# A change to a kernel

A Trainium2 kernel in Tile. Each change is traced through the code before it is run; then its result is given, and at the end why.

## The inputs

From the reference program:

~~~python
D_MODEL = 1024
BATCH = 1
SEQ = 512
DEPTH = 1
N_META = 16
EPS = 1e-6
DA_HEADS = 4
DA_HEAD_DIM = 64
DA_V_DIM = 2 * DA_HEAD_DIM
DA_WIDTH = DA_HEADS * DA_V_DIM
ROPE_THETA = 500000.0
ROPE_DIM = DA_HEAD_DIM // 4
Q_BLOCK = 128
GLA_HEADS = 4
GLA_DK = 64
GLA_DV = 128
GLA_WIDTH = GLA_HEADS * GLA_DV
GLA_GATE_RANK = 16
GLA_TAU = 16.0
GLA_CHUNK = 64
MIX_WIDTH = DA_WIDTH + GLA_WIDTH
IN_SIZES = (DA_HEADS * 2 * DA_HEAD_DIM, DA_HEADS * 2 * DA_HEAD_DIM, DA_WIDTH, GLA_HEADS * GLA_DK, GLA_HEADS * GLA_DK, GLA_WIDTH, GLA_WIDTH, GLA_GATE_RANK, GLA_GATE_RANK)
IN_WIDTH = sum(IN_SIZES)
PEER_HEADS = 8
PEER_NKEYS = 128
PEER_EXPERTS = PEER_NKEYS * PEER_NKEYS
PEER_KEY_DIM = 128
PEER_TOPK = 16
PEER_BLOCK = 256
POOL_WINDOWS = (2, 4, 8, 16)
N_POOL_GROUPS = 4
D_POOL = D_MODEL // 2
POOL_GROUP = D_POOL // N_POOL_GROUPS
N_HEADS = 8
D_LAT = D_MODEL // 8
N_IDX_HEADS = 8
D_IDX = 32
INDEX_SCALE = (N_IDX_HEADS ** -0.5) * (D_IDX ** -0.5)
ATTN_SCALE = D_LAT ** -0.5
def setup_inputs(seed=0):
    out = dict(first_inputs(seed))
    for name, value in second_inputs(seed + 1).items():
        if name != "x":
            out[name + "_2"] = value
    return out
def setup_inputs(seed=0):
    import zlib
    import numpy as np
    out = dict(_drawn_inputs(seed))
    spreads = {}
    factors = {'gla_norm_w': 2.697, 'b_gate_2': 8.0, 'kv_norm_g_2': 3.579}
    for name, (base, spread) in spreads.items():
        noise = np.random.default_rng([zlib.crc32(name.encode()), seed]).standard_normal(out[name].shape)
        drawn = base * np.exp(spread * noise) if base else spread * noise
        out[name] = jnp.asarray(drawn.astype(out[name].dtype))
    for name, factor in factors.items():
        out[name] = (out[name] * factor).astype(out[name].dtype)
    return out
~~~

## The kernel

This version passes the check below. Parts that the changes do not touch are left out, as marked.

~~~python
from contextlib import ExitStack, contextmanager
import numpy as np
import concourse.bass as bass
import concourse.tile as tile
from concourse import mybir
F32 = mybir.dt.float32
F32R = mybir.dt.float32r
I32 = mybir.dt.int32
U32 = mybir.dt.uint32
BF16 = mybir.dt.bfloat16
F16 = mybir.dt.float16
AF = mybir.ActivationFunctionType
ALU = mybir.AluOpType
AX = mybir.AxisListType
P = 128
D = 1024
S = 512
M = 16
T = S + M
# ... lines 20 to 25 stand in the diff
DA_H, DA_D, DA_V = 4, 64, 128
GLA_SUB = 32
NSUB = P // GLA_SUB
TAU = 16.0
PH, PK, PTOP = 8, 128, 16
ND = 3
ASIDE = (2, 3)
TAIL = (2, 0, 1)
GT = 32
GI = 4
GN = 8
GSCALE = 4096.0
UB = 3
# ... lines 39 to 79 left out
def row_broadcast(ap, n):
    return bass.AP(tensor=ap.tensor, offset=ap.offset, ap=[[0, P], [1, n]])
class Weights:
    def __init__(self, tc, chunks, ahead=2):
        self.tc = tc
        self.nc = tc.nc
        self.chunks = chunks
        self.raw = {}
        self.parts = {}
        self.n_dma = 0
        self.n_split = 0
        self.i = 0
        self.limit = 0
# ... lines 93 to 102 stand in the diff
    def dma(self, upto):
        while self.n_dma < min(upto, self.limit):
            name, nk, ncol, srcs = self.chunks[self.n_dma]
            t = self.raw_pool.tile([P, CW], F32, name="wraw", tag="wraw")
            v = t[:, 0:nk * ncol].rearrange("p (k c) -> p k c", k=nk)
            for k0, n, c0, nc_, src in srcs:
                self.nc.sync.dma_start(out=v[:, k0:k0 + n, c0:c0 + nc_], in_=src)
            self.raw[self.n_dma] = t
            self.n_dma += 1
    def split(self, upto):
        while self.n_split < min(upto, self.limit):
            i = self.n_split
            self.dma(i + 1)
            name, nk, ncol, srcs = self.chunks[i]
            n = nk * ncol
            raw = self.raw.pop(i)
            hi = self.hi_pool.tile([P, CW], F32R, name="whi", tag="whi")
            lo = self.lo_pool.tile([P, CW], F32R, name="wlo", tag="wlo")
            self.nc.scalar.copy(hi[:, 0:n], raw[:, 0:n])
            self.nc.vector.tensor_tensor(out=lo[:, 0:n], in0=raw[:, 0:n], in1=hi[:, 0:n].bitcast(F32), op=ALU.subtract)
            self.parts[i] = tuple(x[:, 0:n].rearrange("p (k c) -> p k c", k=nk) for x in (hi, lo))
            self.n_split += 1
    def next(self, name):
# ... lines 126 to 128 left out
        self.split(i + 1)
        self.dma(i + self.ahead + 1)
        self.split(i + 2)
# ... lines 132 to 134 left out
def cols(w, c0, n, k0=0, nk=None):
    nk = nk or w.shape[0] // P
    return w[k0 * P:(k0 + nk) * P, c0:c0 + n].rearrange("(k p) c -> p k c", p=P)
class Kernel:
    def __init__(self, ctx, tc, a, chunks):
        self.ctx, self.tc, self.nc, self.a = ctx, tc, tc.nc, a
        nc = self.nc
        self.const = ctx.enter_context(tc.tile_pool(name="const", bufs=1, reuse_waits="tile"))
        self.small = ctx.enter_context(tc.tile_pool(name="small", bufs=4, reuse_waits="tile"))
        self.xT = ctx.enter_context(tc.tile_pool(name="xT", bufs=1, reuse_waits="tile"))
        self.hold = ctx.enter_context(tc.tile_pool(name="hold", bufs=1, reuse_waits="tile"))
        self.ws = Weights(tc, chunks)
    def load_const(self, name, shape):
        t = self.const.tile(shape, F32, name=name)
# ... lines 149 to 151 left out
        return self.pool(name, bufs, space=bass.MemoryType.PSUM, **kw)
    @contextmanager
    def banks(self, p, a, b):
        with ExitStack() as st:
            self.ps_p = st.enter_context(self.psum("ps_p", p)) if p else None
            self.ps_a = st.enter_context(self.psum("ps_a", a)) if a else None
            self.ps_b = st.enter_context(self.psum("ps_b", b)) if b else None
            yield
    def pbank(self):
        return self.ps_p.tile([P, 512], F32, name="pp", tag="pp") if self.ps_p else self.bank()
# ... lines 162 to 165 left out
    def mm3(self, out, wh, wl, xh, xl, start, stop):
        mm = self.nc.tensor.matmul
        mm(out, lhsT=wh, rhs=xh, start=start, stop=False)
        mm(out, lhsT=wh, rhs=xl, start=False, stop=False)
        mm(out, lhsT=wl, rhs=xh, start=False, stop=stop)
    def split(self, hi, lo, src):
        self.nc.scalar.copy(hi, src)
        self.nc.vector.tensor_tensor(out=lo, in0=src, in1=hi.bitcast(F32), op=ALU.subtract)
    def rs_tile(self, name, n, dt=F32):
        return self.small.tile([P, 5], dt, name=name)[:, 0:n]
    def rstd(self, ss, n, width):
        ms = self.rs_tile("rs_ms", n)
        self.nc.vector.tensor_scalar(out=ms, in0=ss, scalar1=1.0 / width, scalar2=EPS, op0=ALU.mult, op1=ALU.add)
        return self.rsqrt(ms, n)
    def rsqrt(self, ms, n):
# ... lines 181 to 183 left out
        nc.vector.tensor_scalar(out=y.bitcast(I32), in0=bits, scalar1=-1.0, scalar2=float(0x5F3759DF), op0=ALU.mult, op1=ALU.add)
        nc.vector.tensor_scalar(out=nh, in0=ms, scalar1=-0.5, scalar2=None, op0=ALU.mult)
        for _ in range(3):
# ... lines 187 to 191 left out
            nc.vector.scalar_tensor_tensor(out=y, in0=t, scalar=1.5, in1=y, op0=ALU.add, op1=ALU.mult)
        return y
    @contextmanager
    def scratch(self):
        with self.tc.tile_pool(name="scr", bufs=2, reuse_waits="tile") as self.scr:
            yield
    def row_gain(self, name, tag="gain"):
        t = self.scr.tile([P, D], F32, name=tag, tag=tag, bufs=1)
        ap = self.a[name]
        self.nc.sync.dma_start(out=t, in_=row_broadcast(ap, D))
        return t
    def xt_tiles(self):
        hi = self.xT.tile([P, KD, T], F32R, name="xt_hi", tag="xt_hi")
        lo = self.xT.tile([P, KD, T], F32R, name="xt_lo", tag="xt_lo")
        return hi, lo
    def transpose_split(self, src, rows, hi, lo, col):
        nc = self.nc
        for g, part in enumerate(src):
            ps = self.bank()
            for j in range(4):
                nc.tensor.transpose(ps[:, j * P:j * P + rows], part[:rows, j * P:(j + 1) * P], self.ident[:rows, :rows])
            pv = ps.rearrange("p (j c) -> p j c", j=4)[:, :, 0:rows]
            self.split(hi[:, 4 * g:4 * g + 4, col:col + rows], lo[:, 4 * g:4 * g + 4, col:col + rows], pv)
    def normed(self, out, ap, rows, gain, aside=False):
        nc = self.nc
        if aside:
            nc.gpsimd.tensor_tensor(out=out, in0=ap, in1=gain[:rows], op=ALU.mult)
        ss = self.small.tile([P, 1], F32, name="ss")
        if rows < P:
            nc.vector.memset(ss, 1.0)
        junk = self.scr.tile([P, D], BF16, name="junk", tag="junk", bufs=1)
        nc.scalar.activation(junk[:rows], ap, AF.Square, accum_out=ss[:rows])
        r = self.rstd(ss, 1, D)
        if aside:
            nc.scalar.activation(out, out, AF.Copy, scale=r[:rows])
        else:
            nc.vector.scalar_tensor_tensor(out=out, in0=ap, scalar=r[:rows], in1=gain[:rows], op0=ALU.mult, op1=ALU.mult)
    def norm_T(self, ap, rows, gain, hi, lo, col, keep=None, aside=False):
        xs = self.scr.tile([P, D], F32, name="xs", tag="xs", bufs=2) if keep is None else keep
        self.normed(xs[:rows], ap, rows, gain, aside)
        self.transpose_split([xs[:, 0:512], xs[:, 512:D]], rows, hi, lo, col)
    def square_sum(self, ap, out):
        junk = self.scr.tile([P, D], BF16, name="junk", tag="junk", bufs=1)
        self.nc.scalar.activation(junk, ap, AF.Square, accum_out=out)
    def norm_twice(self, b, g1, g2, eng):
        nc = self.nc
        h = self.hb(b)
        hg = self.scr.tile([P, D], F32, name="hg", bufs=2)
# ... lines 240 to 244 left out
        nc.vector.tensor_scalar(out=ms[:, 0:1], in0=ss[:, 0:1], scalar1=1.0 / D, scalar2=EPS, op0=ALU.mult, op1=ALU.add)
        nc.vector.reciprocal(out=inv, in_=ms[:, 0:1])
        nc.vector.tensor_scalar(out=ms[:, 1:2], in0=ss[:, 1:2], scalar1=inv, scalar2=1.0 / D, op0=ALU.mult, op1=ALU.mult)
        nc.vector.tensor_scalar(out=ms[:, 1:2], in0=ms[:, 1:2], scalar1=EPS, scalar2=None, op0=ALU.add)
# ... lines 249 to 251 left out
        xs = self.scr.tile([P, D], F32, name="xs", tag="xs", bufs=2)
# ... lines 253 to 255 left out
    def norm_meta(self, name, gain, hi, lo, tag, bufs):
        t = self.scr.tile([P, D], F32, name=tag, tag=tag, bufs=bufs)[:M]
        self.nc.sync.dma_start(out=t, in_=self.a[name])
        self.norm_T(t, M, gain, hi, lo, 0)
    def proj_T(self, wh, wl, m, hi, lo, put, rows=P, full=True):
        c0 = m * P
        for t0, t1 in full if isinstance(full, tuple) else HALVES if full else ((M, T),):
            ps = self.pbank()[:rows, 0:t1 - t0]
            for k in range(KD):
                self.mm3(ps, wh[:, k, c0:c0 + rows], wl[:, k, c0:c0 + rows], hi[:, k, t0:t1], lo[:, k, t0:t1], k == 0, k == KD - 1)
            put(ps, t0, t1)
    def proj_copy(self, w, m, hi, lo, out, scale=None, rows=P, full=True):
        o = M if out.shape[-1] == S else 0
        def put(ps, t0, t1):
            if scale is None:
                self.nc.scalar.copy(out[:rows, t0 - o:t1 - o], ps)
            else:
                self.nc.scalar.activation(out[:rows, t0 - o:t1 - o], ps, AF.Copy, scale=scale)
        self.proj_T(w[0], w[1], m, hi, lo, put, rows, full)
    def token_blocks(self):
# ... lines 276 to 281 stand in the diff
        for wh, wl in parts:
            for k in range(wh.shape[1]):
                self.mm3(ps, hi[:, i, t0:t0 + rows], lo[:, i, t0:t0 + rows], wh[:, k, 0:n], wl[:, k, 0:n], i == 0, i == total - 1)
                i += 1
        return ps
    def load(self, b):
        self.nc.sync.dma_start(out=self.h[:, b, :], in_=self.a["x"][0, b * P:(b + 1) * P, :])
    def hb(self, b, half=None):
        return self.h[:, b, :] if half is None else self.h[:, b, half * 512:(half + 1) * 512]
    def mix1(self, st):
        nc, a, ws = self.nc, self.a, self.ws
        with self.banks(2, 2, 2), ExitStack() as left:
# ... lines 294 to 300 stand in the diff
                    for b in range(NB):
                        if b + 1 < NB:
                            self.load(b + 1)
                        self.norm_T(self.hb(b), P, gain, hi, lo, M + b * P, aside=b in ASIDE)
                        if b == 0:
                            self.norm_meta("meta_tokens", gain, hi, lo, "meta", 1)
# ... lines 307 to 319 stand in the diff
                            self.gla_pair(p, w, pr, mixg)
                        self.da_qk(r1, r2, hi, lo)
# ... lines 322 to 333 stand in the diff
                    for i, c in enumerate((0.8, 0.5)):
                        nc.vector.tensor_scalar(out=gains[:, i, :], in0=gains[:, i, :], scalar1=c, scalar2=None, op0=ALU.mult)
                    pads = [p1.tile([P, 4, 32], F32, name=f"pad{i}") for i in range(2)]
                    for t in pads:
                        nc.gpsimd.memset(t, 0.0)
                    for b in range(NB):
                        self.head_norms(p3, mixg[:, b, :], gains[:, 1, :])
                    rows = []
                    for b in range(NB):
# ... lines 343 to 355 stand in the diff
                w1 = [ws.next("w_out"), ws.next("w_out")]
                with self.scratch():
                    gain = self.row_gain("ln2_w")
                    for b in range(NB):
                        self.add_rows(w1, mh, ml, b, 1)
                        if b == NB - 1:
                            right.close()
                            self.pe_base = self.base_stack.enter_context(self.pool("pe_base", side="right"))
                            self.hn = self.pe_base.tile([P, D], F32, name="hn")
                        self.norm_T(self.hb(b), P, gain, *self.xt, M + b * P, self.hn if b == NB - 1 else None)
    def add_rows(self, parts, hi, lo, b, half):
        hv = self.hb(b, half)
        self.nc.vector.tensor_tensor(out=hv, in0=self.proj_rows(parts, hi, lo, b + 1), in1=hv, op=ALU.add)
# ... lines 369 to 391 stand in the diff
                nc.sync.dma_start(out=w[d * 16:(d + 1) * 16, :], in_=a["gla_gate_w2_" + nm][0])
                bias = q1.tile([P, 2], F32, name="w2b" + nm)
                nc.sync.dma_start(out=bias, in_=a["gla_gate_b_" + nm][0].rearrange("(c p) -> p c", p=P))
                for pr in range(2):
                    ps = self.bank2()
                    for h in range(2):
                        nc.tensor.matmul(ps[:, h, 0:HALF], lhsT=w[:, pr * P:(pr + 1) * P], rhs=zT[:, h * HALF:(h + 1) * HALF], start=True, stop=True)
                    nc.scalar.activation(z[:, 2 * d + pr].rearrange("p (a b) -> p a b", a=2), ps[:, :, 0:HALF], AF.Identity, bias=bias[:, pr:pr + 1])
            nc.scalar.activation(e, z, AF.Abs)
            nc.scalar.activation(e, e, AF.Exp, scale=-1.0)
            nc.scalar.activation(e, e, AF.Ln, bias=1.0)
            for d in range(2):
                for pr in range(2):
                    i = 2 * d + pr
                    nc.vector.scalar_tensor_tensor(out=z[:, i], in0=z[:, i], scalar=0.0, in1=e[:, i], op0=ALU.min, op1=ALU.subtract)
                    c = self.cum[d][pr]
# ... lines 408 to 414 stand in the diff
            self.proj_copy(w, pr, hi, lo, self.gqT[:, pr], scale=0.125)
        w = ws.next("gk")
        for pr in range(2):
            self.proj_copy(w, pr, hi, lo, self.gkT[:, pr])
        self.gv = p1.tile([P, 5, 512], F32, name="gv")
        for c in range(2):
            w = ws.next("gv")
            for b, (_, n) in enumerate(self.token_blocks()):
                nc.scalar.copy(self.gv[:n, b, 256 * c:256 * c + 256], self.proj_rows([w], hi, lo, b, 256))
    def da_qk(self, q1, q2, hi, lo):
        nc, a, ws = self.nc, self.a, self.ws
        rope_c = q1.tile([P, T], F32, name="rope_c")
        rope_s = q1.tile([P, T], F32, name="rope_s")
# ... lines 428 to 450 stand in the diff
        for c in range(2):
            w = ws.next("dv")
            cs = slice(256 * c, 256 * c + 256)
            for b in range(NB):
                nc.scalar.copy(self.dv[:, b, cs], self.proj_rows([w], hi, lo, b + 1, 256))
            m = q2.tile([M, 256], F32, name="dvmeta", bufs=1)
            nc.scalar.copy(m, self.proj_rows([w], hi, lo, 0, 256))
# ... lines 458 to 473 stand in the diff
            nc.sync.dma_start(out=v[:, i, :], in_=row_broadcast(a["da_lambda_" + nm], DA_D))
        pr = pool.tile([P, 2, DA_D], F32, name="lamp")
        for i in range(2):
            nc.vector.tensor_tensor(out=pr[:, i, :], in0=v[:, 2 * i, :], in1=v[:, 2 * i + 1, :], op=ALU.mult)
# ... lines 478 to 490 stand in the diff
            den = self.small.tile([P, 2], F32, name="da_den")
# ... lines 492 to 500 stand in the diff
                nc.vector.tensor_reduce(out=nm[:, c:c + 1], in_=sv, axis=AX.XY, op=ALU.max)
                nc.vector.tensor_scalar(out=nm[:, c:c + 1], in0=nm[:, c:c + 1], scalar1=-0.125, scalar2=None, op0=ALU.mult)
                pt = p2.tile([P, T], F32, name=f"prob{c}")
                nc.scalar.activation(pt.rearrange("p (a b) -> p a b", a=2), sv, AF.Exp, bias=nm[:, c:c + 1], scale=0.125,
                                     accum_out=den[:, c:c + 1])
                pr.append(pt)
            r = self.small.tile([P, 2], F32, name="da_r")
            nc.vector.reciprocal(out=r, in_=den)
            nc.vector.tensor_tensor(out=r[:, 1:2], in0=r[:, 1:2], in1=self.nlam, op=ALU.mult)
            nc.gpsimd.tensor_tensor(out=pr[1], in0=pr[1], in1=r[:, 1:2].to_broadcast([P, T]), op=ALU.mult)
            nc.vector.scalar_tensor_tensor(out=pr[0], in0=pr[0], scalar=r[:, 0:1], in1=pr[1], op0=ALU.mult, op1=ALU.add)
            nc.gpsimd.tensor_copy(out=pad[:, h, 0:M], in_=pr[0][:, 0:M])
            ps = self.bank()
# ... lines 514 to 520 stand in the diff
        po = self.bank()
        nc.tensor.matmul(po, lhsT=aTm, rhs=self.dvm, start=True, stop=False)
        for h in range(DA_H):
            hs = slice(h * P, (h + 1) * P)
            for j in range(4):
                nc.tensor.matmul(po[:, hs], lhsT=aT[:, h, j, :], rhs=dv[:, j, hs], start=False, stop=h == 3 and j == 3)
        nc.scalar.copy(mix, po)
    def gla_pair(self, p, w, pr, mix):
        nc = self.nc
        SC = 1.0 / TAU
        G, NS = GLA_SUB, S // GLA_SUB
        gq, gk, gv = self.gqT[:, pr, :], self.gkT[:, pr, :], self.gv
        cum = [self.cum[d][pr] for d in range(2)]
        mids = p.tile([P, 2, NS], F32, name="mids")
        ref = p.tile([P, 2, NB], F32, name="bref")
        qd, qo, kd = [], [], []
        for d in range(2):
            c = cum[d]
# ... lines 539 to 541 left out
            for dst, n, r, nm in ((qd, G, mids, "qd"), (qo, P, ref, "qo")):
                e = w.tile([P, S], F32, name="qe", bufs=1)
                nc.vector.tensor_tensor(out=e.rearrange("p (n g) -> p n g", g=n), in0=c[:, M:T].rearrange("p (n g) -> p n g", g=n),
                                        in1=r[:, d, :, None].to_broadcast([P, S // n, n]), op=ALU.subtract)
                nc.scalar.activation(e, e, AF.Exp, scale=SC)
                q = p.tile([P, S], F32, name=f"{nm}{d}")
                nc.gpsimd.tensor_tensor(out=q, in0=e, in1=gq[:, M:T], op=ALU.mult)
                dst.append(q)
# ... lines 550 to 554 left out
        for b in range(NB):
            s0 = M + b * P
            ko = [None, None]
            for d in range(2):
                c = cum[d]
# ... lines 560 to 573 left out
            for kb in range(5):
                rows = M if kb == 0 else P
                t = w.tile([P, 2, P], F32, name=f"at{kb}", bufs=1)
                if kb - 1 == b:
# ... lines 578 to 588 left out
                    nc.gpsimd.tensor_tensor(out=t, in0=t, in1=t2, op=ALU.add)
                else:
# ... lines 591 to 593 left out
                    for h in range(2):
                        o = 64 * h
                        nc.tensor.matmul(ps[:rows, h, 0:P], lhsT=ko[d][o:o + 64, c0:c0 + rows],
                                         rhs=qo[d][o:o + 64, b * P:(b + 1) * P], start=True, stop=True)
                    nc.scalar.copy(t[:rows], ps[:rows, :, 0:P])
                at.append(t)
            po = self.bank()
            for h in range(2):
                hd = 2 * pr + h
                for kb in range(5):
                    rows = M if kb == 0 else P
                    nc.tensor.matmul(po[:, h * P:(h + 1) * P], lhsT=at[kb][:rows, h, :], rhs=gv[:rows, kb, hd * P:(hd + 1) * P],
                                     start=kb == 0, stop=kb == 4)
            nc.scalar.copy(mix[:, b, 256 * pr:256 * (pr + 1)], po[:, 0:256])
    def pool(self, name, bufs=1, **kw):
        return self.tc.tile_pool(name=name, bufs=bufs, reuse_waits="tile", **kw)
    def peer(self, outer):
        nc, tc, a = self.nc, self.tc, self.a
        hi, lo = self.xt
        GB = NB - 1
        base = self.pe_base
        with ExitStack() as st:
# ... lines 616 to 618 left out
            dram = st.enter_context(tc.tile_pool(name="pe_dram", bufs=1, space=bass.MemoryType.DRAM))
# ... lines 620 to 623 left out
            left, right = [st.enter_context(ExitStack()) for _ in range(2)]
            kept = {}
            with self.pool("pe_u", 2, side="right") as up:
# ... lines 627 to 644 left out
    def route_all(self, hi, lo, idx, gate, gates, GB, fill):
        nc, tc, a = self.nc, self.tc, self.a
        with self.pool("rt1") as p1:
# ... lines 648 to 651 left out
            with self.ws.opened("wq", 2), self.pool("rt0", 2) as q2:
                sk = q2.tile([P, 16, P], F32, name="sk", bufs=1)
                for g in range(4):
                    raw = q2.tile([P, 4, P], F32, name="skraw")
# ... lines 656 to 660 left out
                for c in range(8):
                    wh, wl = self.ws.next("wq")
                    qT = q2.tile([P, 2, S], F32, name="pqT")
# ... lines 664 to 724 left out
    def spread_gates(self, fill, g2, iota, ijg, gates, t0):
        nc = self.nc
        ps = self.bank()
        for r in range(3):
            nc.tensor.transpose(ps[:, r * P:(r + 1) * P], ijg[:, r, :], self.ident)
        it, jt, gh, gl = [g2.tile([P, P], F16, name=n) for n in ("it", "jt", "gh", "gl")]
# ... lines 731 to 735 left out
        for t in range(P // GT):
            stage = g2.tile([P, PK, GT], F32, name="stage", bufs=1)
            for m0 in range(0, GT, GN):
# ... lines 739 to 747 left out
                for m in range(0, GN, 4):
                    pg = self.bank()
# ... lines 750 to 825 left out
    def experts(self, n, parts, blocks=range(ND)):
        c, v = parts
        for b in blocks:
            for j in range(2):
                bs, cs = slice(b * P, (b + 1) * P), slice(j * 512, (j + 1) * 512)
                self.mm3(self.accs[b][j], c[0][:, bs], c[1][:, bs], v[0][:, cs], v[1][:, cs], n == 0, n == PK - 1)
    def dense_values(self, outer, cp, vp, left, right, kept, acts, gates, gather, GB):
        nc = self.nc
        with ExitStack() as st:
            ps_acc = st.enter_context(self.psum("ps_acc", 1))
            self.accs = [[ps_acc.tile([P, 512], F32, name=f"acc{b}{j}") for j in range(2)] for b in range(ND)]
            for n, i in enumerate(range(SPILL, PK)):
# ... lines 838 to 840 left out
            cp = right.enter_context(self.pool("pe_c1", 2, side="right"))
            self.index_tiles(outer)
            self.scratch_left = outer.enter_context(ExitStack())
            self.scratch_left.enter_context(self.scratch())
            lp = st.enter_context(self.pool("pe_last", VT))
            ap = st.enter_context(self.pool("pe_acts", 2))
            gains = [self.row_gain(n, f"gain{i}") for i, n in enumerate(("final_norm_w", "norm1_g_2"))]
            self.xt = self.xt_tiles()
            self.norm_meta("meta_2", gains[1], *self.xt, "xs", 2)
            def done(b, eng=nc.gpsimd):
                xs = self.norm_twice(b, *gains, eng)
                return lambda: self.transpose_split([xs[:, 0:512], xs[:, 512:D]], P, *self.xt, M + b * P)
            last = []
            for i in range(SPILL):
                at = ap.tile([P, ND * P], F32, name="at")
# ... lines 856 to 868 left out
            right.close()
            self.base_stack.close()
            outer.enter_context(self.ws.opened("down"))
            self.ws.dma(self.ws.i + 2)
            self.pending = []
            for b in TAIL:
# ... lines 875 to 878 left out
                for j in range(2):
                    hv = self.hb(b, j)
                    nc.vector.tensor_tensor(out=hv, in0=self.accs[b][j], in1=hv, op=ALU.add)
# ... lines 882 to 891 left out
    def index_tiles(self, st):
        p0 = st.enter_context(self.pool("l2"))
# ... lines 894 to 896 left out
        self.bias = [p0.tile([P, M + (b + 1) * P], F32, name=f"bias{b}") for b in range(NB)]
        self.fill = p0.tile([P, P], F32, name="fill")
        self.m8 = p0.tile([P, 8], F32, name="m8")
        self.index = st.enter_context(ExitStack())
        q1 = self.q1 = self.index.enter_context(self.pool("sai"))
        self.kiT = q1.tile([P, T], F32, name="kiT")
        self.qiT = q1.tile([P, 2, S], F32, name="qiT")
        self.craw = q1.tile([P, T], F32, name="craw")
# ... lines 905 to 907 left out
    def _layer2(self, out):
        nc, a, ws = self.nc, self.a, self.ws
        hi, lo = self.xt
        cn, cnT, bias, bg = self.cn, self.cnT, self.bias, self.bg
        with ExitStack() as right:
            self.select_keys(hi, lo)
            with self.pool("l2m") as p0:
                mT = p0.tile([P, KD, S], F32, name="mT")
                ws.beside = self.top_keys()
                for r, mixer in ((0, self.pool_mixer), (2, self.short_conv)):
                    with self.pool("bx") as p1:
                        x = p1.tile([P, 4, S], F32, name="br_x")
                        with ExitStack() as st:
                            mixer(st, hi, lo, x)
                        with self.pool("bs") as p2, self.pool("brw", 2) as p3:
                            th, tl = self.split_branch(p2, x, 4)
                            for j2 in range(4):
                                gs = self.branch_gates(p3, r, j2, hi, lo, bg)
                                self.branch_sum(r, j2, 4, th, tl, gs, mT, r == 0)
                for _ in ws.beside:
                    pass
                with self.pool("bg") as p1, self.pool("bx") as p2:
                    qT = p2.tile([P, 8, S], F32, name="qT2")
                    for c in range(4):
                        w = ws.next("q2")
                        for m in range(2):
                            self.proj_copy(w, m, hi, lo, qT[:, 2 * c + m, :], full=False)
                    with self.pool("sa2", 2) as p3:
                        self.sparse_attention(p3, qT, cn, cnT, bias)
                        nc.vector.tensor_scalar(out=bg[:, 8:16], in0=bg[:, 8:16], scalar1=0.5, scalar2=None, op0=ALU.mult)
                        gs = [self.branch_gates(p1, 1, j2, hi, lo, bg, str(j2), True) for j2 in range(4)]
                    with self.pool("bs") as p3:
                        th, tl = self.split_branch(p3, qT, 8)
                        for j2 in range(4):
# ... lines 942 to 951 stand in the diff
            self.xt = self.xt_tiles()
            w1 = [ws.next("w_o"), ws.next("w_o")]
            ffw = right.enter_context(self.pool("ffw", 2))
            with self.scratch():
                gain = self.row_gain("norm2_g_2")
                for b in range(NB):
                    self.add_rows(w1, mh, ml, b, 1)
                    if b < NB - 1:
                        self.norm_T(self.hb(b), P, gain, *self.xt, M + b * P)
                xs = self.scr.tile([P, D], F32, name="xs", tag="xs", bufs=2)
                self.normed(xs, self.hb(b), P, gain)
                first = self.gate_up(ffw, *self.xt, (M, M + 2 * P))
                self.transpose_split([xs[:, 0:512], xs[:, 512:D]], P, *self.xt, M + b * P)
            mo.close()
            self.swiglu(out, ffw, first)
    def gate_up(self, pool, hi, lo, piece, parts=None):
        nc, ws = self.nc, self.ws
        if parts is None:
            parts = ws.next("gate"), ws.next("up"), [pool.tile([P, S], F32, name=f"ffg{m}") for m in range(2)]
        wg, wu, sg = parts
        for m in range(2):
            self.proj_T(*wg, m, hi, lo, lambda ps, t0, t1: nc.scalar.activation(sg[m][:, t0 - M:t1 - M], ps, AF.Silu), full=(piece,))
        for m in range(2):
            self.proj_T(*wu, m, hi, lo, lambda ps, t0, t1: nc.vector.tensor_tensor(
                out=sg[m][:, t0 - M:t1 - M], in0=ps, in1=sg[m][:, t0 - M:t1 - M], op=ALU.mult), full=(piece,))
        return parts
    def split_branch(self, pool, x, n):
        th = pool.tile([P, n, S], F32R, name="br_hi")
        tl = pool.tile([P, n, S], F32R, name="br_lo")
        for j in range(n):
            self.split(th[:, j, :], tl[:, j, :], x[:, j, :])
        return th, tl
    def branch_gates(self, pool, r, j2, hi, lo, bg, tag="", by_tanh=False):
        wg = self.ws.next("gate%d" % r)
        gs = []
        for m in range(2):
            j = 2 * j2 + m
            g = pool.tile([P, S], F32, name="sg%d" % m + tag)
            bias = bg[:, r * 8 + j:r * 8 + j + 1]
            self.proj_T(wg[0], wg[1], m, hi, lo, lambda ps, t0, t1: self.nc.scalar.activation(
                g, ps, *((AF.Tanh, bias, 0.5) if by_tanh else (AF.Sigmoid, bias))), full=False)
            if by_tanh:
                self.nc.vector.tensor_scalar(out=g, in0=g, scalar1=0.5, scalar2=0.5, op0=ALU.mult, op1=ALU.add)
            gs.append(g)
        return gs
    def branch_sum(self, r, j2, n, th, tl, gs, mT, first):
        nc = self.nc
        wy = self.ws.next("wy%d" % r)
        for m in range(2):
# ... lines 1001 to 1004 left out
            if first:
                nc.vector.tensor_tensor(out=mT[:, j, :], in0=ps, in1=g, op=ALU.mult)
            else:
                nc.vector.tensor_tensor(out=g, in0=ps, in1=g, op=ALU.mult)
                nc.gpsimd.tensor_tensor(out=mT[:, j, :], in0=mT[:, j, :], in1=g, op=ALU.add)
    def latent(self, p2, cn, cnT):
        nc, craw = self.nc, self.craw
        kg = p2.tile([P, P], F32, name="kvg", bufs=1)
# ... lines 1013 to 1015 left out
        rows = self.token_blocks()
        raws = []
        for b, (t0, n) in enumerate(rows):
            ps = self.bank()
            nc.tensor.transpose(ps[:n, 0:P], craw[:, t0:t0 + n], self.ident)
            t = p2.tile([P, P], F32, name=f"crow{b}", bufs=1)
            nc.scalar.copy(t[:n], ps[:n, 0:P])
            junk = p2.tile([P, P], F32, name="cjunk")
# ... lines 1024 to 1026 left out
        for b, (t0, n) in enumerate(rows):
# ... lines 1028 to 1030 left out
            nc.scalar.copy(cnT[:, t0:t0 + n], ps[:, 0:n])
    def pool_mixer(self, st, hi, lo, out):
        nc, ws, a = self.nc, self.ws, self.a
        p1 = st.enter_context(self.tc.tile_pool(name="pool_mixer1", bufs=1, reuse_waits="tile"))
        p2 = st.enter_context(self.tc.tile_pool(name="pool_mixer2", bufs=2, reuse_waits="tile"))
        pw = p1.tile([P, 4, P], F32, name="pw")
        nc.sync.dma_start(out=pw, in_=a["pool_w_2"][0].rearrange("g c d -> c g d"))
        psc = p1.tile([P, 4], F32, name="pscale")
        nc.sync.dma_start(out=psc, in_=a["pool_scale_2"][0].rearrange("(g p) -> p g", p=P))
        for g2 in range(2):
            w = ws.next("pool")
            for m in range(2):
                g = 2 * g2 + m
                win = WINDOWS[g]
                u = p2.tile([P, T], F32, name="pu", bufs=1)
# ... lines 1046 to 1048 left out
                while step < win:
                    nxt = p2.tile([P, T], F32, name=f"pwin{i % 2}", bufs=1)
                    lo_t += step
                    nc.vector.tensor_tensor(out=nxt[:, lo_t:T], in0=cur[:, lo_t:T], in1=cur[:, lo_t - step:T - step], op=ALU.add)
# ... lines 1053 to 1055 left out
                d = p2.tile([P, S], F32, name="pd", bufs=1)
                nc.vector.scalar_tensor_tensor(out=d, in0=cur[:, M:T], scalar=1.0 / win, in1=u[:, M:T], op0=ALU.mult, op1=ALU.subtract)
# ... lines 1058 to 1060 left out
    def short_conv(self, st, hi, lo, out):
        nc, ws, a = self.nc, self.ws, self.a
        p1 = st.enter_context(self.tc.tile_pool(name="short_conv1", bufs=1, reuse_waits="tile"))
        p2 = st.enter_context(self.tc.tile_pool(name="short_conv2", bufs=2, reuse_waits="tile"))
# ... lines 1065 to 1096 left out
        ps = self.bank2()
# ... lines 1098 to 1100 left out
    def select_keys(self, hi, lo):
        nc, ws, bias, fill, kiT, qiT = self.nc, self.ws, self.bias, self.fill, self.kiT, self.qiT
        wq, wk = self.w_index
        def first(piece):
# ... lines 1105 to 1114 left out
        q1 = self.q1
# ... lines 1116 to 1160 left out
    def sparse_attention(self, p2, qT, cn, cnT, bias):
        nc = self.nc
        for b in range(NB):
# ... lines 1164 to 1166 left out
            for hg in range(2):
# ... lines 1168 to 1187 left out
                for j in range(b + 2):
                    rows = M if j == 0 else P
# ... lines 1190 to 1193 left out
        nc, ws = self.nc, self.ws
        hi, lo = self.xt
# ... lines 1196 to 1249 left out
        for half in range(2):
# ... lines 1251 to 1281 left out
        for half in range(2):
# ... lines 1283 to 1320 left out
~~~

## The check

Each version is built for the chip and then run in the instruction-level simulator with its race detector on. The run must end, and the outputs must be finite and agree with the reference within bounds. A version can fail by a data race, a semaphore race, a deadlock, NaN or inf, wrong values, a read of memory that it has not written, or a refusal by the build. The simulator fills memory that was never written with NaN and refuses most reads of bytes that still belong to an earlier tile. Tile gives a tile its slot at its first write; tiles of one tag take their slots in the order in which the code first writes them, while other ready work may be reordered; a deadlock over slots is found when the kernel is built.

## Change 1, to the kernel above

~~~diff
--- before.py
+++ after.py
@@ -20,6 +20,7 @@
 NB = S // P
 KD = D // P
 HALF = T // 2
+SIDES = (slice(0, P // 2), slice(P // 2, P))
 HALVES = ((0, M + 2 * P), (M + 2 * P, T))
 EPS = 1e-6
 CW = 2048
@@ -93,10 +94,10 @@
         self.beside = iter(())
         self.ahead = ahead
     @contextmanager
-    def opened(self, upto, bufs=3):
+    def opened(self, upto, bufs=3, raw=2):
         with ExitStack() as st:
             mk = lambda name, bufs: st.enter_context(self.tc.tile_pool(name=name, bufs=bufs, side="right", reuse_waits="tile"))
-            self.raw_pool, self.hi_pool, self.lo_pool = mk("w_raw", 2), mk("w_hi", bufs), mk("w_lo", bufs)
+            self.raw_pool, self.hi_pool, self.lo_pool = mk("w_raw", raw), mk("w_hi", bufs), mk("w_lo", bufs)
             self.limit = max(i for i, c in enumerate(self.chunks) if c[0] == upto) + 1
             yield
             assert self.i == self.limit, (self.i, self.limit)
@@ -276,6 +277,7 @@
         return [(0, M)] + [(M + P * b, P) for b in range(NB)]
     def proj_rows(self, parts, hi, lo, blk, n=512):
         t0, rows = self.token_blocks()[blk]
+        t0 -= T - hi.shape[-1]
         ps = self.pbank()[:rows, 0:n]
         total = sum(wh.shape[1] for wh, _ in parts)
         i = 0
@@ -294,7 +296,7 @@
             with ws.opened("dv", 2):
                 hi, lo = self.xt_tiles()
                 with self.scratch():
-                    self.h = self.hold.tile([P, NB, D], F32, name="h")
+                    self.h = self.hold.tile([P, NB, D], F32, name="x", tag="h")
                     self.load(0)
                     gain = self.row_gain("ln1_w")
                     self.ident = self.load_const("c_ident", [P, P])
@@ -307,13 +309,14 @@
                     self.upper, self.lower = [self.load_const(n, [P, P]) for n in ("c_upper", "c_lower")]
                 pg, pq = [left.enter_context(self.pool(n)) for n in ("mg", "qk")]
                 mixg = pg.tile([P, NB, 512], F32, name="mixg")
-                gr = pg.tile([P, NB, 512], F32, name="gr")
                 self.qT = pq.tile([P, 4, S], F32, name="qT")
-                self.kT = pq.tile([P, 4, T], F32, name="kT")
+                gate_inputs = pq.tile([P, 2, 4, T], F32, name="gi", tag="ks")
+                self.kl = pq.tile([P, 4, T], F32R, name="kl")
                 self.dv = pq.tile([P, NB, 512], F32, name="dv")
                 self.dvm = pq.tile([P, 512], F32, name="dvm")
                 with self.pool("g1") as p1:
-                    self.gla_inputs(p1, hi, lo)
+                    self.gla_inputs(p1, hi, lo, gate_inputs, self.hold.tile([P, 6, T], F32, name="gl", tag="h"))
+                    self.ks = pq.tile([P, 4, 2, T], F32R, name="ks", tag="ks")
                     with self.pool("gla") as p, self.pool("glaw", 2) as w, \
                             self.pool("di1", side="right") as r1, self.pool("di2", 2, side="right") as r2:
                         for pr in range(2):
@@ -322,12 +325,15 @@
                         self.da_v(r2, hi, lo)
             self.base_stack = st.enter_context(ExitStack())
             with ExitStack() as right:
-                right.enter_context(ws.opened("w_out", 2))
+                right.enter_context(ws.opened("w_out", 2, 1))
                 pm = right.enter_context(self.pool("mo", side="right"))
-                mh = pm.tile([P, KD, T], F32R, name="mh")
-                ml = pm.tile([P, KD, T], F32R, name="ml")
-                with self.pool("d1") as p1, self.pool("dat", 2) as p2, self.pool("o2", 2) as p3:
-                    self.nlam = self.da_lambda(p1)
+                mh = pm.tile([P, KD, S], F32R, name="mh")
+                ml = pm.tile([P, KD, S], F32R, name="ml")
+                with self.pool("d1") as p1, ExitStack() as inner:
+                    self.nlam = p1.tile([P, 1], F32, name="lamn")
+                    with self.pool("lam") as p2:
+                        self.da_lambda(p2, self.nlam)
+                    p2, p3 = [inner.enter_context(self.pool(n, 2)) for n in ("dat", "o2")]
                     gains = p1.tile([P, 2, P], F32, name="mgain")
                     nc.sync.dma_start(out=gains[:, 0, :], in_=row_broadcast(a["da_subln_w"], P))
                     nc.sync.dma_start(out=gains[:, 1, :], in_=row_broadcast(a["gla_norm_w"], P))
@@ -343,13 +349,12 @@
                         mixd = p2.tile([P, 512], F32, name="mixd")
                         self.diff_attention(p2, b, pads[b % 2], mixd)
                         if b == 0:
-                            self.out_gate(gr, hi, lo)
+                            self.out_gate(p3, mixg, hi, lo)
                             w0 = [ws.next("w_out"), ws.next("w_out")]
                         self.head_norms(p3, mixd, gains[:, 0, :])
-                        nc.gpsimd.tensor_tensor(out=mixg[:, b, :], in0=mixg[:, b, :], in1=gr[:, b, :], op=ALU.mult)
                         rows.append([mixd, mixg[:, b, :]])
                         for i in ([b - 1] if b else []) + ([b] if b == NB - 1 else []):
-                            self.transpose_split(rows[i], P, mh, ml, M + i * P)
+                            self.transpose_split(rows[i], P, mh, ml, i * P)
                             self.add_rows(w0, mh, ml, i, 0)
                 left.close()
                 self.xt = self.xt_tiles()
@@ -369,23 +374,22 @@
     def head_norms(self, pool, x, gain):
         nc = self.nc
         ss = self.small.tile([P, 4], F32, name="mss")
-        sq = pool.tile([P, 4, P], F32, name="msq")
+        sq = pool.tile([P, 4, P], F32, name="msq", bufs=1)
         nc.scalar.activation(sq, x.rearrange("p (h v) -> p h v", h=4), AF.Square)
         nc.vector.tensor_reduce(out=ss, in_=sq, axis=AX.X, op=ALU.add)
         r = self.rstd(ss, 4, P)
         for h in range(4):
             xh = x[:, h * P:(h + 1) * P]
             nc.vector.scalar_tensor_tensor(out=xh, in0=xh, scalar=r[:, h:h + 1], in1=gain, op0=ALU.mult, op1=ALU.mult)
-    def gla_inputs(self, p1, hi, lo):
+    def gla_inputs(self, p1, hi, lo, inputs, sums):
         nc, a, ws = self.nc, self.a, self.ws
-        self.cum = [[p1.tile([P, T], F32, name=f"cum{d}{pr}") for pr in range(2)] for d in range(2)]
+        self.cum = [[sums[:, 2 * d + pr] for pr in range(2)] for d in range(2)]
         with self.pool("gi1") as q1:
             zT = q1.tile([32, T], F32, name="zT")
             self.proj_copy(ws.next("z"), 0, hi, lo, zT, rows=32)
             ones = q1.tile([P, T], F32, name="ones")
             nc.gpsimd.memset(ones, 1.0)
-            z = q1.tile([P, 4, T], F32, name="gz")
-            e = q1.tile([P, 4, T], F32, name="ge")
+            z, e = inputs[:, 0], inputs[:, 1]
             for d, nm in enumerate(("f", "b")):
                 w = q1.tile([32, 256], F32, name="w2" + nm)
                 nc.gpsimd.memset(w, 0.0)
@@ -408,7 +412,7 @@
                     nc.vector.tensor_tensor_scan(out=c, data0=ones, data1=z[:, i], initial=0.0, op0=ALU.mult, op1=ALU.add)
                     if d == 1:
                         nc.vector.tensor_tensor(out=c, in0=z[:, i], in1=c, op=ALU.subtract)
-        self.gqT = p1.tile([P, 2, T], F32, name="gqT")
+        self.gqT = sums[:, 4:6]
         self.gkT = p1.tile([P, 2, T], F32, name="gkT")
         w = ws.next("gq")
         for pr in range(2):
@@ -428,23 +432,35 @@
         rot = q1.tile([P, P], F32, name="rot")
         for t, nm in ((rope_c, "c_rope_c"), (rope_s, "c_rope_s"), (rot, "c_rot")):
             nc.sync.dma_start(out=t, in_=a[nm])
-        def rope(out):
-            def put(ps, t0, t1):
-                raw = q2.tile([P, 512], F32, name="rraw")[:, 0:t1 - t0]
+        def rope(put):
+            def take(ps, t0, t1):
+                raw = q2.tile([P, HALVES[0][1]], F32, name="rraw")[:, 0:t1 - t0]
                 nc.scalar.copy(raw, ps)
                 ps2 = self.pbank()[:, 0:t1 - t0]
                 nc.tensor.matmul(ps2, lhsT=rot, rhs=raw, start=True, stop=True)
-                t = q2.tile([P, 512], F32, name="rtmp")[:, 0:t1 - t0]
+                t = q2.tile([P, HALVES[0][1]], F32, name="rtmp")[:, 0:t1 - t0]
                 nc.vector.tensor_tensor(out=t, in0=ps2, in1=rope_s[:, t0:t1], op=ALU.mult)
                 nc.gpsimd.tensor_tensor(out=raw, in0=raw, in1=rope_c[:, t0:t1], op=ALU.mult)
-                o = T - out.shape[1]
-                nc.vector.tensor_tensor(out=out[:, t0 - o:t1 - o], in0=raw, in1=t, op=ALU.add)
+                put(raw, t, t0, t1)
+            return take
+        def put_q(h):
+            def put(raw, t, t0, t1):
+                nc.vector.tensor_tensor(out=self.qT[:, h, t0 - M:t1 - M], in0=raw, in1=t, op=ALU.add)
             return put
-        for nm, dst, full in (("dq", self.qT, False), ("dk", self.kT, True)):
+        def put_k(h):
+            def put(raw, t, t0, t1):
+                nc.vector.tensor_tensor(out=raw, in0=raw, in1=t, op=ALU.add)
+                for c, (own, other) in enumerate((SIDES, SIDES[::-1])):
+                    high = self.ks[own, h, c, t0:t1]
+                    nc.scalar.copy(high, raw[own])
+                    nc.scalar.copy(self.ks[other, h, c, t0:t1], raw[own])
+                    nc.vector.tensor_tensor(out=self.kl[own, h, t0:t1], in0=raw[own], in1=high.bitcast(F32), op=ALU.subtract)
+            return put
+        for nm, put, first in (("dq", put_q, M), ("dk", put_k, 0)):
             for half in range(2):
                 wh, wl = ws.next(nm)
                 for m in range(2):
-                    self.proj_T(wh, wl, m, hi, lo, rope(dst[:, 2 * half + m, :]), full=full)
+                    self.proj_T(wh, wl, m, hi, lo, rope(put(2 * half + m)), full=((first, HALVES[0][1]), HALVES[1]))
     def da_v(self, q2, hi, lo):
         nc, ws = self.nc, self.ws
         nc.gpsimd.memset(self.dvm, 0.0)
@@ -458,16 +474,18 @@
             for j in range(2):
                 h = 2 * c + j
                 nc.sync.dma_start(out=self.dvm[32 * h:32 * h + M, h * P:(h + 1) * P], in_=m[:, j * P:(j + 1) * P])
-    def out_gate(self, gr, hi, lo):
+    def out_gate(self, pool, mix, hi, lo):
         nc, ws = self.nc, self.ws
         for c in range(2):
             w = ws.next("gr")
             for b in range(NB):
-                g = gr[:, b, 256 * c:256 * c + 256]
+                g = pool.tile([P, 256], F32, name="gr")
                 ps = self.proj_rows([w], hi, lo, b + 1, 256)
                 nc.scalar.activation(g, ps, AF.Tanh, scale=0.5)
                 nc.vector.scalar_tensor_tensor(out=g, in0=g, scalar=1.0, in1=ps, op0=ALU.add, op1=ALU.mult)
-    def da_lambda(self, pool):
+                x = mix[:, b, 256 * c:256 * c + 256]
+                nc.gpsimd.tensor_tensor(out=x, in0=x, in1=g, op=ALU.mult)
+    def da_lambda(self, pool, neg):
         nc, a = self.nc, self.a
         v = pool.tile([P, 4, DA_D], F32, name="lamv")
         for i, nm in enumerate(("q1", "k1", "q2", "k2")):
@@ -478,13 +496,16 @@
         s = pool.tile([P, 2], F32, name="lams")
         nc.vector.tensor_reduce(out=s, in_=pr, axis=AX.X, op=ALU.add)
         nc.scalar.activation(s, s, AF.Exp)
-        neg = pool.tile([P, 1], F32, name="lamn")
         nc.vector.tensor_tensor(out=neg, in0=s[:, 1:2], in1=s[:, 0:1], op=ALU.subtract)
         nc.vector.tensor_scalar(out=neg, in0=neg, scalar1=-(0.8 - 0.6), scalar2=None, op0=ALU.add)
-        return neg
     def diff_attention(self, p2, b, pad, mix):
         nc = self.nc
-        qT, kT, dv = self.qT, self.kT, self.dv
+        ks, kl, dv = self.ks, self.kl, self.dv
+        qs = p2.tile([P, 4, 2, P], F32R, name="qs", bufs=1)
+        for c, (own, other) in enumerate((SIDES, SIDES[::-1])):
+            x, high = self.qT[own, :, b * P:(b + 1) * P], qs[own, :, c, :]
+            nc.scalar.copy(high, x)
+            nc.vector.tensor_tensor(out=qs[other, :, c, :], in0=x, in1=high.bitcast(F32), op=ALU.subtract)
         aT = p2.tile([P, 4, 4, P], F32, name="aT", bufs=1)
         for h in range(DA_H):
             nm = self.small.tile([P, 2], F32, name="da_nm")
@@ -492,9 +513,9 @@
             ps = [self.bank2() for c in range(2)]
             for j in range(2):
                 for c in range(2):
-                    o = 64 * c
-                    nc.tensor.matmul(ps[c][:, j, 0:HALF], lhsT=qT[o:o + 64, h, b * P:(b + 1) * P],
-                                     rhs=kT[o:o + 64, h, j * HALF:(j + 1) * HALF], start=True, stop=True)
+                    kj = slice(j * HALF, (j + 1) * HALF)
+                    nc.tensor.matmul(ps[c][:, j, 0:HALF], lhsT=qs[:, h, c, :], rhs=ks[:, h, c, kj], start=True, stop=False)
+                    nc.tensor.matmul(ps[c][:, j, 0:HALF], lhsT=qs[SIDES[c], h, c, :], rhs=kl[SIDES[c], h, kj], start=False, stop=True)
             pr = []
             for c in range(2):
                 sv = ps[c][:, :, 0:HALF]
@@ -514,7 +535,7 @@
             for j in range(4):
                 nc.tensor.transpose(ps[:, j * P:(j + 1) * P], pr[0][:, M + j * P:M + (j + 1) * P], self.ident)
             nc.scalar.copy(aT[:, h, :, :], ps.rearrange("p (j c) -> p j c", j=4))
-        aTm = p2.tile([P, P], F32, name="aTm")
+        aTm = p2.tile([P, P], F32, name="aTm", bufs=1)
         ps = self.bank()
         nc.tensor.transpose(ps[:, 0:P], pad.rearrange("p h k -> p (h k)"), self.ident)
         nc.scalar.copy(aTm, ps[:, 0:P])
@@ -942,10 +963,10 @@
                             self.branch_sum(1, j2, 8, th, tl, gs[j2], mT, False)
                 mo = right.enter_context(ExitStack())
                 pm = mo.enter_context(self.pool("mo", side="right"))
-                mh = pm.tile([P, KD, T], F32R, name="mh")
-                ml = pm.tile([P, KD, T], F32R, name="ml")
+                mh = pm.tile([P, KD, S], F32R, name="mh")
+                ml = pm.tile([P, KD, S], F32R, name="ml")
                 for j in range(KD):
-                    self.split(mh[:, j, M:T], ml[:, j, M:T], mT[:, j, :])
+                    self.split(mh[:, j, :], ml[:, j, :], mT[:, j, :])
             w0 = [ws.next("w_o"), ws.next("w_o")]
             for b in range(NB):
                 self.add_rows(w0, mh, ml, b, 0)
~~~

### Trace

1. Hunks in order.
 - Constants: `SIDES`, two slices of 64 partitions.
 - `opened`: a `raw` count for tag `wraw`.
 - `proj_rows`: `t0 -= T - hi.shape[-1]`.
 - `mix1`, first: the hold tile becomes `name="x", tag="h"`.
 - `mix1`, second: `gr` and `kT` go; `gate_inputs` (tag `ks`), `kl`, a hold tile `gl` (tag `h`) and `ks` (tag `ks`) come.
 - `mix1`, third: `w_out` with one raw slot; `mh`/`ml` have S columns; `lam` becomes a pool of its own.
 - `mix1`, fourth: `out_gate(p3, mixg, ...)`; transposes go to column `i * P`.
 - `head_norms`: `msq` gets one slot. `gla_inputs`: `cum`, `gqT` lie in `gl`; `z`, `e` lie in `gi`.
 - `da_qk`: `put_q`, `put_k` write `qT`, `ks`, `kl`. `out_gate`: small `gr` tile, product into `mixg`. `da_lambda`: writes `neg`.
 - `diff_attention`: `qs`, two F32R matmuls per bank; `aTm` gets one slot. Layer 2: `mh`/`ml` have S columns.

2. `proj_rows`. With the T-wide `hi` (528), the shift is 0, and block 0 starts at 0 as before. With `mh` (512), the shift is 16: `add_rows` passes `b + 1`, so b = 0 gives 16 - 16 = 0, b = 1 gives 128, b = 3 gives 384. The writer `transpose_split(..., i * P)` fills 0, 128, ..., 384. Layer 2 fills `mh[:, j, :]` from the 512-wide `mT`. The columns agree.

3. `wraw` with one slot. At the first `next` i, `split(i + 1)` consumes chunk i, `dma(i + 3)` traces the loads of i+1 and i+2, and `split(i + 2)` consumes i+1; at later ones chunk i is already consumed and the load of i+1 already traced. Could the load of i+2 block that split? The load of i+2 needs chunk i+1's slot, freed by the copy and subtract in `split(i + 2)`. Those need only the load of i+1, traced earlier on the same queue, plus a hi/lo slot. No printed line makes the split of i+1 depend on the load of i+2, so this place closes.

4. Tag `ks` in pool `qk`, one slot. `gi` is 2*4*528*4 = 16896 bytes; `ks` is 4*2*528*4 = 16896. `z` and `e` are written by activations in `gla_inputs`, and their last reads are the scan and the d = 1 subtract there. The first write of `ks` is in `put_k`, in `da_qk`, later. Nothing in `da_qk` is needed by those reads. `gi` can therefore be released before `ks` is first written.

5. Tag `h` in pool `hold`, `bufs=1`. `x` is 4*1024*4 = 16384 bytes; `gl` is 6*528*4 = 12672 bytes, so one slot of 16384 serves both. First trip: `self.load(0)` writes `x` through `self.h`, then b = 0..3 load and normalise it. Then `gla_inputs` writes `sums`: the scan `tensor_tensor_scan(out=c, ...)` with `c = sums[:, 2 * d + pr]` is the first write of `gl`, and needs the slot. Is `x` finished with by then?
 `self.h` still names tile `x`. Later accesses in `mix1` are `self.add_rows(w0, mh, ml, i, 0)` with `hv = self.hb(b, half)` as `in1` and `out`, then `add_rows(w1, ...)` and `self.norm_T(self.hb(b), ...)`. Later still, `peer` and layer 2 use `hb`.

6. Could a new tile under tag `h` with a reload close that? The name `x` with `tag="h"` leaves room for one, so all of `mix1` is searched. Between `gla_inputs` and the first `add_rows` the lines are `gla_pair`, `da_qk`, `da_v`, `base_stack`, `ws.opened("w_out", 2, 1)`, `pm`, `lam`, gains, pads, head norms, `diff_attention`, `out_gate`. None assigns `self.h` and none calls `self.load`; the only load calls are `self.load(0)` and `self.load(b + 1)` in the first norm loop. Unprinted lines of `gla_pair` are unchanged by the diff, and before the change there was nothing to reload. The residual rows are not brought back.

7. What then happens to the slot? A tile's release depends on all of its accessors, and the accessors of `x` include every later `add_rows`. The first write of `gl` waits for that release. The chain onward: `gl` holds `cum` and `gqT`, read by `gla_pair`, which writes `mixg`; `mixg` goes through `head_norms`, `out_gate` and `transpose_split` into `mh`/`ml`; `proj_rows` multiplies those, and `add_rows` adds the result into `x`. So `add_rows` on `x` needs `gl`, `gl` needs the slot of `x`, and that needs `add_rows` done. This is a cycle, whatever the order of other ready work. The alternative form, a refused read of `x` bytes after `gl` took them, would require the slot to be handed over while accessors of `x` remain, which the release rule does not do.

8. Score split. For c = 0, `own` is partitions 0-63 and `other` 64-127; for c = 1 the reverse. `qs[own]` holds q high, `qs[other]` q low; `ks` holds k high on both halves. The K = 128 matmul gives qh*kh + ql*kh; the K = 64 one adds qh*kl, with `lhsT` and `rhs` both on `SIDES[c]`. `start=True` comes first in each bank, and both write the same 264 columns (1056 bytes of 2048). Each of the four (c, j) pairs has a separate bank. Both operands are F32R. The cross-half subtract has two inputs starting in one quadrant, which meets the Trainium skill's VectorE page on two SBUF inputs; only its output starts elsewhere. These values are consistent.

9. `put_q` runs on (16, 272) and (272, 528), writing columns 0-255 and 256-511 of `qT`; `put_k` covers 0-527. `rraw` needs at most 272 columns, and `HALVES[0][1]` is 272. All bytes read later are written.

10. `out_gate` runs at b = 0 after the loop of `head_norms` over all four `mixg` rows, and multiplies every block in both column halves. Row 0 is transposed only in trip b = 1. The product that was removed from the loop is thus covered. `nlam` is filled by `da_lambda(p2, self.nlam)` before use.

11. Ranking: the single-slot cycle of steps 5-7 is certain on every schedule and is met while slots are assigned, before any value is computed. The other places close on printed lines. The forecast is a deadlock over tag `h`, found at build, with a refused stale read of `x` as the less likely form.

Verdict before the run: it deadlocks (chance of passing: 4 in 100).

### Result

The version deadlocked.

~~~text
DeadlockException: Deadlock detected!
Tile whi_520 (needed by I-522, InstTensorCopy from kernel.py::122) is waiting for a slot of tag 'whi' (without tag= or offset=, a tile's tag is its name) of pool 'w_hi' (bufs=2); all of that tag's slots are held by whi_309, whi_410.
Tile wraw_629 (needed by I-630, InstDMACopy from kernel.py::110) is waiting for a slot of tag 'wraw' (without tag= or offset=, a tile's tag is its name) of pool 'w_raw' (bufs=2); all of that tag's slots are held by wraw_408, wraw_518.
Tile gl_294 (needed by I-439, InstActivation from kernel.py::274) is waiting for a slot of tag 'h' of pool 'hold' (bufs=1); all of that tag's slots are held by x_90.
Tile pp_466 (needed by I-467, InstMatmult from kernel.py::169) is waiting for a slot of tag 'pp' (without tag= or offset=, a tile's tag is its name) of pool 'ps_p' (bufs=2); all of that tag's slots are held by pp_414, pp_440.
If the tiles on a line above must be live at the same time, raise bufs= for their tag or give some of them another tag.
  line 1338, in kernel: with tile.TileContext(nc, schedule_with_timeline_sim=True) as tc:
~~~

## Trying a fix

Steps 5 to 7 found this fault: `gl_294`, needed by I-439, waits for tag `h` of pool `hold` (bufs=1), held by `x_90`; the `whi`, `wraw` and `pp` lines are likely its backlog. Step 6's missing reload is supplied after `gla_pair`'s last reads.

~~~diff
--- before.py
+++ after.py
@@ -326,4 +326,7 @@
             self.base_stack = st.enter_context(ExitStack())
             with ExitStack() as right:
+                self.h = self.hold.tile([P, NB, D], F32, name="h", tag="h")
+                for b in range(NB):
+                    self.load(b)
                 right.enter_context(ws.opened("w_out", 2, 1))
                 pm = right.enter_context(self.pool("mo", side="right"))
~~~

Tile `x` now ends with the first norms, `gl` with `gla_pair`, and the new `h` is loaded before any `add_rows`, so the three take the one slot in turn. The norms leave `x` unchanged, so the reload restores the same rows. The slot stays 16384 bytes. The remaining risk is a second fault hidden behind the first, such as the single `wraw` slot for `w_out` or the score split; both looked closed on printed lines. Chance of passing: 88 in 100.

The patched version passed the check.

The run confirms that the reload ends the deadlock, and that no second fault behind it fails the check; the patched version was not run on a chip. The patch cures the fault and keeps the shared slot. It gives up nothing of the change, at the price of a second read of `a["x"]` that waits for `gl`. By the printed lines the same lines could also stand right after the `gla_pair` loop, before `self.da_qk(r1, r2, hi, lo)`.

## Why change 1 failed

The rule comes from the code and the message: tag `h` of pool `hold` has `bufs=1`, so a second tile of that tag waits until every accessor of the first is done. Before the change the residual was the only tile shown under that tag, and `cum` and `gqT` had tiles of their own in pool `g1`, so `self.h` could keep one tile through to `add_rows`.

On a chip. The build stops while the instructions are being ordered, so no program exists and nothing reaches a chip.

On a chip. The build stops while the instructions are being ordered, so no program exists and nothing reaches a chip.

The trace in hindsight. Steps 5 to 7 decided it, and they hold: the shared single slot, the search that found no rebinding of `self.h`, and the cycle through `add_rows`. Step 5 takes the scan as the first write of `gl`, which holds in code order; the message shows the `gqT` activation in `proj_copy` as the instruction held up, so the scheduler reached that write first. The pass of the patched version settles for the check the doubts on `wraw` with one slot, tag `ks`, the shifted columns and the split scores, since those lines are unchanged there. Step 4 is loose about `e`: its last read is the `scalar_tensor_tensor` before the scan, and only `z` is read by the scan and the subtract. Its conclusion on tag `ks` stands.

To carry over. When a change puts a second tile under the tag of a long-lived single-slot tile, list every later access made through an attribute such as `self.h`. If one of them needs work that goes through the second tile, the wait for the slot closes a cycle. Either rebind the attribute to a new tile, refilled where its old contents are still needed, before those accesses, or give the second tile a slot of its own by another tag or more `bufs`.
